# A change to a kernel

A Trainium2 kernel in raw Bass. Each change is traced through the code before it is run; then its result is given, and at the end why.

## The inputs

From the reference program:

~~~python
D_MODEL = 1024
BATCH = 1
SEQ = 512
DEPTH = 2
CHUNK = 64
N_MIXERS = 2
HEAD_SIZE = 64
N_HEADS = D_MODEL // HEAD_SIZE
D_FF = 4 * D_MODEL
CONV_WIDTH = 3
D_DECAY_LORA = 64
D_AAA_LORA = 64
D_MV_LORA = 32
D_GATE_LORA = 160
N_CONV_LAYERS = (DEPTH + 1) // 2
N_RWKV_LAYERS = DEPTH // 2
N_VRES = max(N_RWKV_LAYERS - 1, 0)
N_MOD = 6
NORM_EPS = 1e-6
GN_EPS = 64e-5
N_A_LAYERS = DEPTH // 2
N_B_LAYERS = DEPTH - N_A_LAYERS
GDN_HEADS = 8
GDN_DK = 128
GDN_DV = 128
GDN_KDIM = GDN_HEADS * GDN_DK
GDN_VDIM = GDN_HEADS * GDN_DV
QKV_DIM = 2 * GDN_KDIM + GDN_VDIM
GDN_PROJ_DIM = QKV_DIM + GDN_VDIM + 2 * GDN_HEADS
CONV_WIDTH_2 = 4
SB_HEADS = 8
SB_DH = D_MODEL // SB_HEADS
SB_DIM = SB_HEADS * SB_DH
Q_BLOCK = 128
D_FF_2 = -(-8 * D_MODEL // (3 * 256)) * 256
EPS = 1e-6
_drawn_inputs = setup_inputs
def setup_inputs(seed=0):
    out = dict(first_inputs(seed))
    for name, value in second_inputs(seed + 1).items():
        if name != "x":
            out[name + "_2"] = value
    return out
def setup_inputs(seed=0):
    import zlib
    import numpy as np
    out = dict(_drawn_inputs(seed))
    spreads = {}
    factors = {'rw_w1': 8.0,
     'rw_w2': 8.0,
     'rw_a0': 7.363,
     'rw_a1': 7.137,
     'rw_a2': 7.176,
     'rw_k_k': 2.97,
     'rw_ln_w': 7.011,
     'rw_ln_b': 8.0,
     'attn_norm_2': 5.245,
     'ffn_norm_2': 5.213,
     'gdn_o_gain_2': 8.0,
     'kv_norm_2': 24.507,
     'k_gain_2': 24.186,
     'sb_q_gain_2': 23.656}
    for name, (base, spread) in spreads.items():
        noise = np.random.default_rng([zlib.crc32(name.encode()), seed]).standard_normal(out[name].shape)
        drawn = base * np.exp(spread * noise) if base else spread * noise
        out[name] = __import__('jax').numpy.asarray(drawn.astype(out[name].dtype))
    for name, factor in factors.items():
        out[name] = (out[name] * factor).astype(out[name].dtype)
    return out
~~~

## The kernel

This version passes the check below. Parts that the changes do not touch are left out, as marked.

~~~python
from contextlib import ExitStack
import numpy as np
import concourse.bass as bass
from concourse import mybir
from concourse.alu_op_type import AluOpType as ALU
F32 = mybir.dt.float32
F32R = mybir.dt.float32r
ACT = mybir.ActivationFunctionType
SCRATCH = 4096
P = 128
T = 512
KT = 8
D = 1024
COLS = {}
def _cols():
    at = 0
# ... lines 17 to 20 left out
        COLS[name] = (at, n)
        at += n
    return at
NCOL = _cols()
# ... lines 25 to 32 left out
        parts.append(np.ascontiguousarray(np.broadcast_to(a, (P, a.shape[1])), dtype=np.float32))
# ... lines 34 to 91 left out
    def up(self, *step):
        self.n += 1
        if not self.final and step in self.value:
            raise ValueError(f"{self.handle.name} {step} counted twice")
        if self.final and self.value.get(step) != self.n:
            raise ValueError(f"{self.handle.name} {step} counted otherwise")
        self.value[step] = self.n
        return self.handle, 1
    def at(self, *step):
        return self.handle, (self.value[step] if self.final else 1)
# ... lines 102 to 105 left out
    def use(self, key, tally, *step, hold=False):
        while self.n % len(self.tiles) in self.held:
            self.n += 1
        i = self.n % len(self.tiles)
        self.n += 1
        if hold:
            self.held.add(i)
        if key in self.turn:
            raise ValueError(f"{key} planned twice")
        self.turn[key] = (i, self.last[i], tally)
        self.last[i] = (tally, step)
    def let_go(self, key):
        self.held.discard(self.turn[key][0])
    def tile(self, key):
        return self.tiles[self.turn[key][0]]
    def free(self, key):
        _, last, tally = self.turn[key]
        return last[0].at(*last[1]) if last else (tally.handle, 0)
class Nothing:
    def then_inc(self, sem, n):
        return self
# ... lines 127 to 133 left out
    def wait_ge(self, sem, value):
        pass
# ... lines 136 to 138 left out
    def wait_ge(self, sem, value):
        if self.reached.get(sem.name, 0) < value:
            self.reached[sem.name] = value
            self.e.wait_ge(sem, value)
# ... lines 143 to 161 left out
def build(nc, x, cols, crow, tab, w, lo2, out):
    ctx = ExitStack()
    with ctx:
        at = [SCRATCH + 128]
# ... lines 166 to 171 left out
        X = place("X", [P, KT, T], F32)
        hh_at = at[0]
        HH = place("HH", [P, KT, T], F32R)
        HL = place("HL", [P, KT, T], F32R)
# ... lines 176 to 183 left out
        CC = place("CC", [P, NCOL], F32)
        TB = place("TB", [P, NMAIN], F32)
        MOD = place("MOD", [P, 96], F32)
        ADA = place("ADA", [P, 4, 512], F32)
        EX = place("EX", [P, 512], F32)
        RST = place("RST", [P, T], F32)
        ACC = place("ACC", [P, T], F32)
        TMP = place("TMP", [P, 2, T], F32)
        SM = place("SM", [P, 64], F32)
        row_at = at[0]
        CROW = place("CROW", [P, D], F32)
# ... lines 195 to 200 stand in the diff
            a, n = COLS[name]
            assert i < n
            return CC[:, a + i:a + i + 1]
        EPS = {1e-6: 0, 64e-5: 1, 1e-12: 2}
        def eps_col(v):
            a, _ = TAB["eps"]
            return TB[:, a + EPS[v]:a + EPS[v] + 1]
# ... lines 208 to 210 left out
        def modcol(layer, which, k):
            a = 48 * layer + 8 * which + k
            return MOD[:, a:a + 1]
        PS = [ctx.enter_context(nc.psum_tensor(f"ps{i}", [P, 512], F32)) for i in range(8)]
        def semaphore(name):
            return ctx.enter_context(nc.semaphore(name))
        s_cols, s_row, s_tab = semaphore("s_cols"), semaphore("s_row"), semaphore("s_tab")
        s_x = [semaphore(f"s_x{i}") for i in range(4)]
        s_st = [semaphore(f"s_st{i}") for i in range(3)]
        s_ad = [semaphore(f"s_ad{i}") for i in range(8)]
# ... lines 221 to 225 left out
        mm, norm_mm = tally("dense_summed"), tally("norm_summed")
        scan_mm, gdn_mm, att_mm = tally("scan_summed"), tally("gdn_summed"), tally("att_summed")
        hi, half, out_act = tally("weight_high"), tally("input_high"), tally("out_activated")
        norm_act, square = tally("norm_activated"), tally("squared")
        scan_act, gdn_act, att_act = tally("scan_activated"), tally("gdn_activated"), tally("att_activated")
        lo, ada = tally("weight_low"), tally("modulation_summed")
        norm_vec, out_vec, res = tally("norm_vector"), tally("out_vector"), tally("residual_added")
        scan_vec, gdn_vec, att_vec = tally("scan_vector"), tally("gdn_vector"), tally("att_vector")
        took, scaled = tally("input_read"), tally("weight_scaled")
        sumsq, scan_pool, gdn_pool = tally("squares_added"), tally("scan_pool"), tally("gdn_pool")
        att_pool = tally("att_pool")
        sched = order()
        chunk = [pos for pos, (name, _) in enumerate(sched) if name != "ada"]
# ... lines 239 to 243 left out
        J = {"conv_in": runs("cin", 0, 12), "conv_out": runs("cout", 0, 4), "r": runs("rkv", 0, 4),
# ... lines 245 to 276 left out
        big, sml, tmp = Ring(PS[0:4]), Ring(PS[4:8]), Ring([TMP[:, 0, :], TMP[:, 1, :]])
# ... lines 278 to 280 left out
        def sync_load(e, pos):
            name, i = sched[pos]
            _, kt, c = STREAM[name]
            if pos >= 3:
                before, b = sched[pos - 3]
                if before == "ada":
                    e.wait_ge(*ada.at(2 * b + 1))
                else:
                    e.wait_ge(*lo.at(number[before, b]))
# ... lines 290 to 298 left out
        def vector_low(e, j, part=0, parts=1):
            pos = chunk[j]
            _, kt, c = shape(j)
            n = kt * c
            cut = slice(n * part // parts, n * (part + 1) // parts)
            e.wait_ge(*hi.at(j))
            o = e.tensor_tensor(WL[:, j % 3, cut], ST[:, pos % 3, cut], WH[:, j % 3, cut].bitcast(F32),
                                ALU.subtract)
            if part == parts - 1:
                o.then_inc(*lo.up(j))
        def scalar_take(e, key):
            for pos in take[key]:
                if sched[pos][0] != "ada":
                    scalar_high(e, number[sched[pos]])
        def vector_take(e, key):
            for pos in take[key]:
                name, i = sched[pos]
                if name == "ada":
                    vector_sums(e, pos, i)
                else:
                    if name == "lwa":
                        vector_scale(e, pos)
                    vector_low(e, number[sched[pos]])
        def vector_scale(e, pos):
            tile = ST[:, pos % 3, :].rearrange("p (k c) -> p k c", k=KT)
            e.wait_ge(*landed(pos))
            e.wait_ge(s_cols, 16)
            for c, n, tag in ((P, 1, "W"), (P + 64, 4, "A")):
                a = COLS["mu"][0] + 8 * n
                part = tile[:, :, c:c + 64]
                e.tensor_tensor(part, part, CC[:, a:a + 8][:, :, None].broadcast_to((P, KT, 64)),
                                ALU.mult).then_inc(*scaled.up(tag))
            e.wait_ge(*scaled.at("A"))
            e.tensor_tensor(tile[:, :, 0:P], tile[:, :, 0:P], tile[:, :, P:2 * P],
                            ALU.subtract).then_inc(*scaled.up("rest"))
        def halves(j):
            _, kt, c = shape(j)
# ... lines 336 to 342 stand in the diff
                                   scale=1.0, scalar=col("ada_b", f), op0=ALU.mult, op1=ALU.add,
                                   accum_out=MOD[:, f:f + 1]).then_inc(*ada.up(f))
        def vector_sums(e, pos, n):
# ... lines 346 to 352 stand in the diff
            e.wait_ge(s_cols, 16)
            e.wait_ge(*ada.at(a + 7))
            e.scalar_tensor_tensor(out=SM[:, s:s + 8], in0=MOD[:, a:a + 8], scalar=1.0, in1=CC[:, g:g + 8],
                                   op0=ALU.add, op1=ALU.mult).then_inc(*norm_vec.up(tag, "gain"))
        def plan_squares(tag):
            for k in range(1, KT):
                plan_square(tag, k)
        def plan_square(tag, k):
            if k == KT - 1 and tag != "final":
                tmp.use(("square", tag, k), norm_mm, tag)
# ... lines 363 to 366 left out
        def sums_of(tag):
            return EX if tag == "attn0" else ACC
        def scalar_square(e, tag, k):
            for t in squares_of(tag):
                scale = 1.0
                if t == "attn0":
                    scale = SM[:, 56 + k:57 + k]
# ... lines 374 to 376 left out
                e.activation(tmp.tile(("square", t, k)) if k else sums_of(t)[:, :], X[:, k, :], ACT.Square,
                             scale=scale).then_inc(*square.up(t, k))
# ... lines 379 to 388 left out
        def scalar_both(e):
            g = CC[:, COLS["final_g"][0]:COLS["final_g"][0] + 8]
            e.wait_ge(*norm_vec.at("both", "v"))
            e.activation(SM[:, 48:56], SM[:, 56:64], ACT.Ln).then_inc(*norm_act.up("both", "ln"))
            e.wait_ge(*norm_act.at("both", "ln"))
            e.activation(SM[:, 48:56], SM[:, 48:56], ACT.Exp, scale=-0.5).then_inc(*norm_act.up("both", "exp"))
        def vector_both(e):
            a, b = COLS["final_g"][0], COLS["attn_norm"][0]
            g, v, r, t = CC[:, a:a + 8], SM[:, 56:64], SM[:, 48:56], SM[:, 16:24]
            e.wait_ge(s_cols, 16)
            e.tensor_tensor(v, g, g, ALU.mult).then_inc(*norm_vec.up("both", "g2"))
            e.wait_ge(*norm_vec.at("both", "g2"))
            e.tensor_scalar(v, v, 1e-6, None, ALU.add).then_inc(*norm_vec.up("both", "v"))
            yield
            e.wait_ge(*norm_act.at("both", "exp"))
            e.tensor_tensor(t, r, r, ALU.mult).then_inc(*norm_vec.up("both", "r2"))
            e.wait_ge(*norm_vec.at("both", "r2"))
            e.tensor_tensor(t, t, v, ALU.mult).then_inc(*norm_vec.up("both", "r"))
            e.wait_ge(*norm_vec.at("both", "r"))
            e.tensor_scalar(t, t, -0.5, 1.5, ALU.mult, ALU.add).then_inc(*norm_vec.up("both", "s"))
            e.wait_ge(*norm_vec.at("both", "s"))
            e.tensor_tensor(t, t, r, ALU.mult).then_inc(*norm_vec.up("both", "rstd"))
            e.wait_ge(*norm_vec.at("both", "rstd"))
            e.tensor_tensor(v, v, t, ALU.mult).then_inc(*norm_vec.up("both", "root"))
            e.tensor_tensor(r, g, CC[:, b:b + 8], ALU.mult).then_inc(*norm_vec.up("both", "gain"))
            yield
        def plan_rms(tag):
            sml.use(("rms", tag), norm_vec, tag, "r")
            tmp.use(("rms", tag), norm_vec, tag, "rstd")
        def tensor_rms(e, tag, sums=ACC):
# ... lines 419 to 421 left out
            e.wait_ge(*sml.free(("rms", tag)))
            o = e.matmul(sml.tile(("rms", tag))[:, :], tb("ones"), sums[:, :], start=True, stop=last)
# ... lines 424 to 427 left out
            o.then_inc(*norm_mm.up(tag))
        def scalar_rsqrt(e, into, ps, scale, eps, step, *key):
            n = into.shape[0]
            e.activation(into, ps, ACT.Ln, scale=scale, bias=eps_col(eps)[0:n]).then_inc(*step.up(*key, "ln"))
            e.wait_ge(*step.at(*key, "ln"))
            e.activation(into, into, ACT.Exp, scale=-0.5).then_inc(*step.up(*key, "exp"))
        def vector_rsqrt(e, into, also, ps, scale, eps, step, *key):
# ... lines 435 to 440 left out
            e.scalar_tensor_tensor(out=into, in0=also, scalar=1.5, in1=into, op0=ALU.add,
                                   op1=ALU.mult).then_inc(*step.up(*key, "rstd"))
        def scalar_rms(e, tag, eps=1e-6):
            e.table("natural_log_exp_and_others")
            e.wait_ge(*norm_mm.at(tag))
            scalar_rsqrt(e, RST[:, :], sml.tile(("rms", tag))[:, :], 1.0 / D, eps, norm_act, tag)
        def vector_rms(e, tag, eps=1e-6):
            e.wait_ge(*norm_act.at(tag, "exp"))
# ... lines 449 to 457 left out
        def vector_split(e, tag, gcol, bcol, of=None, ks=range(KT)):
            def low(k):
                e.wait_ge(*half.at(tag, k))
                t = tmp.tile(("split", tag, k))
                if bcol:
                    e.scalar_tensor_tensor(out=HL[:, k, :], in0=t, scalar=bcol(k), in1=HH[:, k, :].bitcast(F32),
                                           op0=ALU.add, op1=ALU.subtract).then_inc(*norm_vec.up(tag, "lo", k))
                else:
                    e.tensor_tensor(HL[:, k, :], t, HH[:, k, :].bitcast(F32),
                                    ALU.subtract).then_inc(*norm_vec.up(tag, "lo", k))
            e.wait_ge(s_cols, 16)
            e.wait_ge(*norm_vec.at(of or tag, "rstd"))
            for k in ks:
                e.wait_ge(*tmp.free(("split", tag, k)))
                e.scalar_tensor_tensor(out=tmp.tile(("split", tag, k)), in0=X[:, k, :], scalar=gcol(k),
                                       in1=RST[:, :], op0=ALU.mult,
                                       op1=ALU.mult).then_inc(*norm_vec.up(tag, "t", k))
# ... lines 475 to 479 left out
        def scalar_split(e, tag, bcol, free, of=None, ks=range(KT)):
            if free and not of:
                e.wait_ge(*mm.at(*free))
            for k in ks:
# ... lines 484 to 486 left out
                e.activation(HH[:, k, :], tmp.tile(("split", tag, k)), ACT.Identity,
                             bias=bcol(k) if bcol else 0.0).then_inc(*half.up(tag, k))
# ... lines 489 to 515 left out
        def tensor_dense(e, tag, H, L, high, low, after=None, hooked=True, begun=(0,), norm=None, first=0):
            for n, j in enumerate(J[tag]):
# ... lines 518 to 520 left out
                e.wait_ge(*lo.at(j))
# ... lines 522 to 538 left out
        def vector_residual(e, tag, gcol, layer, which, then=None):
            for m, ks in residual_turns(tag, then):
# ... lines 541 to 546 left out
                if gcol:
                    e.wait_ge(*ada.at(48 * layer + 8 * which + m))
                    e.scalar_tensor_tensor(out=X[:, m, :], in0=ps[:, :], scalar=gcol(m), in1=X[:, m, :],
                                           op0=ALU.mult, op1=ALU.add).then_inc(*res.up(tag, m))
                else:
                    e.tensor_tensor(X[:, m, :], X[:, m, :], ps[:, :], ALU.add).then_inc(*res.up(tag, m))
                for k in ks[1]:
                    vector_low_input(e, then, k)
        def vector_low_input(e, tag, k):
            e.wait_ge(*half.at(tag, k))
            e.scalar_tensor_tensor(out=HL[:, k, :], in0=X[:, k, :], scalar=UNSCALED[tag](k),
                                   in1=HH[:, k, :].bitcast(F32), op0=ALU.mult,
                                   op1=ALU.subtract).then_inc(*norm_vec.up(tag, "lo", k))
        UNSCALED = {"ffn0": lambda k: col("ffn_norm", k), "ffn1": lambda k: col("ffn_norm", 8 + k),
                    "kv": lambda k: col("kv_norm", k), "attn1": lambda k: col("attn_norm", 8 + k)}
# ... lines 562 to 575 left out
                if squares or then:
                    e.wait_ge(*res.at(tag, m))
                if squares:
                    scalar_square(e, squares, m)
                for k in ks[1]:
                    scalar_high_input(e, then, k, mm.at(*before) if before else mm.at(tag, 7))
        def scalar_high_input(e, tag, k, free):
            e.wait_ge(*free)
# ... lines 584 to 589 stand in the diff
                for m in (2 * n, 2 * n + 1):
                    if m % 6 in (0, 2):
                        big.use(("conv_in", m), out_act, "conv_in", m)
                        tmp.use(("gate", m), out_vec, "u", m + 1)
                    elif m % 6 in (1, 3):
                        big.use(("conv_in", m), out_vec, "u", m)
                    else:
                        big.use(("conv_in", m), out_vec, "y", m)
            plan_residual("conv_out", "mlp0")
        def conv_high(k):
# ... lines 600 to 616 stand in the diff
        def scalar_conv(e):
            for k in range(KT):
                e.wait_ge(s_x[k // 2], 16)
# ... lines 620 to 631 stand in the diff
            scalar_high(e, 2)
            for n, j in enumerate(J["conv_in"]):
                scalar_take(e, ("take", j))
                for m in (2 * n, 2 * n + 1):
                    k = 2 * (m // 6) + m % 2
                    if m % 6 in (0, 2):
                        e.wait_ge(*mm.at("conv_in", m))
                        e.wait_ge(*tmp.free(("gate", m)))
                        e.activation(tmp.tile(("gate", m)), big.tile(("conv_in", m))[:, :],
# ... lines 641 to 689 stand in the diff
                for m in (2 * n, 2 * n + 1):
                    ps = big.tile(("conv_in", m))
                    f = m % 2 if m % 6 > 3 else m % 6 // 2
                    k = 2 * (m // 6) + f
                    e.wait_ge(*mm.at("conv_in", m))
                    if m % 6 in (1, 3):
                        e.wait_ge(*out_act.at("conv_in", m - 1))
                        e.wait_ge(*scan_pool.at("pad"))
# ... lines 698 to 704 left out
                        e.tensor_scalar(CV[:, f, :], U[:, f, 0:T], col("conv_w", k), None,
                                        ALU.mult).then_inc(*out_vec.up("c0", m))
                        for q in (1, 2):
                            e.wait_ge(*out_vec.at(f"c{q - 1}", m))
                            e.scalar_tensor_tensor(out=CV[:, f, :], in0=U[:, f, q:q + T],
                                                   scalar=col("conv_w", 8 * q + k), in1=CV[:, f, :], op0=ALU.mult,
                                                   op1=ALU.add).then_inc(*out_vec.up(f"c{q}", m))
                    elif m % 6 in (4, 5):
                        e.wait_ge(*out_vec.at("c2", 6 * (m // 6) + 1 + 2 * f))
                        e.tensor_tensor(CV[:, f, :], CV[:, f, :], ps[:, :],
                                        ALU.mult).then_inc(*out_vec.up("y", m))
                        e.wait_ge(*out_act.at("conv_hi", k))
                        e.tensor_tensor(GL[:, k, :], CV[:, f, :], GH[:, k, :].bitcast(F32),
# ... lines 718 to 727 stand in the diff
            for f in (KT + k, k):
                e.dma_start(W0[:, f, :], w["ada"][f // 2, :, D * (f % 2):D * (f % 2) + D]).then_inc(s_ad[k], 16)
        def plan_up(tag):
            for n, j in enumerate(J[tag]):
                plan_take(j)
                for m in (2 * n, 2 * n + 1):
                    big.use((tag, m), out_act, tag, "relu", m)
# ... lines 735 to 739 left out
        def scalar_up(e, tag, before):
            for n, j in enumerate(J[tag]):
                scalar_take(e, ("take", j))
                for m in (2 * n, 2 * n + 1):
# ... lines 744 to 751 left out
                    e.activation(GH[:, m, :], t, ACT.Identity).then_inc(*out_act.up(tag, "high", m))
        def vector_up(e, tag):
            for n, j in enumerate(J[tag]):
                vector_take(e, ("take", j))
                for m in (2 * n, 2 * n + 1):
                    e.wait_ge(*out_act.at(tag, "high", m))
                    e.tensor_tensor(GL[:, m, :], tmp.tile((tag, m)), GH[:, m, :].bitcast(F32),
                                    ALU.subtract).then_inc(*out_vec.up(tag, m))
# ... lines 760 to 765 left out
        def tensor_mlp(e, a):
            tensor_rms(e, f"mlp{a}")
            for g in range(2):
                tensor_dense(e, f"up{a}{g}", HH, HL, split_high(f"mlp{a}"), split_low(f"mlp{a}"))
                tensor_dense(e, f"down{a}{g}", GH, GL, up_high(f"up{a}{g}"), up_low(f"up{a}{g}"))
        def scalar_mlp(e, a, before, then):
# ... lines 772 to 774 left out
            scalar_split(e, f"mlp{a}", lambda k: modcol(a, 3, k), before)
# ... lines 776 to 778 left out
        def vector_mlp(e, a):
# ... lines 780 to 784 left out
            vector_split(e, f"mlp{a}", lambda k: SM[:, s + k:s + k + 1], lambda k: modcol(a, 3, k))
            for g in range(2):
                vector_up(e, f"up{a}{g}")
                next(both, None)
                vector_residual(e, f"down{a}{g}", lambda m: modcol(a, 5, m), a, 5)
# ... lines 790 to 799 left out
        def scalar_gate(e, tag, before, norm):
            for n, j in enumerate(J[tag]):
# ... lines 802 to 806 left out
                e.activation(t, t, ACT.Silu).then_inc(*out_act.up(tag, "silu", n))
                e.wait_ge(*out_vec.at(tag, "value", n))
                e.wait_ge(*mm.at(*before))
                e.activation(GH[:, n, :], t, ACT.Identity).then_inc(*out_act.up(tag, "high", n))
        def vector_gate(e, tag, norm):
            for n, j in enumerate(J[tag]):
                vector_take(e, ("take", j))
                if n == 0 and norm:
                    vector_rms(e, norm)
                    e.wait_ge(*norm_vec.at(norm, "rstd"))
# ... lines 817 to 821 left out
                e.wait_ge(*out_act.at(tag, "silu", n))
                e.tensor_tensor(t, t, RST[:, :], ALU.mult).then_inc(*out_vec.up(tag, "rescaled", n))
# ... lines 824 to 828 left out
                e.tensor_tensor(GL[:, n, :], t, GH[:, n, :].bitcast(F32),
                                ALU.subtract).then_inc(*out_vec.up(tag, "low", n))
# ... lines 831 to 888 left out
        def tensor_lora(e):
# ... lines 890 to 892 left out
            e.wait_ge(*lo.at(j))
            e.wait_ge(*big.free(("lora", 0)))
            for k in range(KT):
                e.wait_ge(*half.at("h", k))
# ... lines 897 to 900 left out
                e.wait_ge(*norm_vec.at("h", "lo", k))
# ... lines 902 to 907 left out
            e.wait_ge(*lo.at(j))
            for i in (2, 3):
                e.wait_ge(*big.free(("lora", i)))
            for k in range(KT):
                e.wait_ge(*half.at("mixG", k))
# ... lines 913 to 916 left out
                e.wait_ge(*norm_vec.at("mixG", "lo", k))
# ... lines 918 to 937 left out
        def scalar_projections(e):
# ... lines 939 to 941 left out
            for k in range(KT):
                e.wait_ge(*norm_vec.at("ht", k))
                e.activation(HT[:, k, 1:T + 1], tmp.tile(("ht", k)), ACT.Identity,
                             bias=modcol(1, 0, k)).then_inc(*half.up("ht", k))
                e.wait_ge(*half.at("ht", k))
                e.wait_ge(*scan_pool.at("first"))
                e.activation(PH[:, k, :], HT[:, k, :], ACT.Identity).then_inc(*half.up("h", k))
# ... lines 949 to 968 left out
        def vector_mix(e, tag, n):
            def low(k):
                e.wait_ge(*half.at("mix" + tag, k))
                if tag == "G":
                    e.wait_ge(*read("h", ("lora", 0), min(k + 1, KT - 1)))
                e.tensor_tensor(HL[:, k, :], tmp.tile(("split", "mix" + tag, k)), HH[:, k, :].bitcast(F32),
                                ALU.subtract).then_inc(*norm_vec.up("mix" + tag, "lo", k))
            for k in range(KT):
                e.wait_ge(*scan_pool.at("diff", k))
                e.wait_ge(*tmp.free(("split", "mix" + tag, k)))
                e.scalar_tensor_tensor(out=tmp.tile(("split", "mix" + tag, k)), in0=VV[:, k, :],
                                       scalar=col("mu", 8 * n + k), in1=HT[:, k, 1:T + 1], op0=ALU.mult,
                                       op1=ALU.add).then_inc(*norm_vec.up("mix" + tag, "t", k))
# ... lines 982 to 984 left out
        def vector_projections(e):
            vector_gain(e, "rwkv", 16, 1, 1, 24)
            vector_rms(e, "rwkv")
            e.wait_ge(*norm_vec.at("rwkv", "rstd"))
            def low(k):
                e.wait_ge(*half.at("h", k))
                e.tensor_tensor(PL[:, k, :], HT[:, k, :], PH[:, k, :].bitcast(F32),
                                ALU.subtract).then_inc(*norm_vec.up("h", "lo", k))
            for k in range(KT):
                e.wait_ge(*tmp.free(("ht", k)))
                e.scalar_tensor_tensor(out=tmp.tile(("ht", k)), in0=X[:, k, :], scalar=SM[:, 24 + k:25 + k],
                                       in1=RST[:, :], op0=ALU.mult, op1=ALU.mult).then_inc(*norm_vec.up("ht", k))
# ... lines 997 to 1011 left out
        def pool_projections(e):
            e.wait_ge(*mm.at("down01", 7))
            e.memset(HT[:, :, 0:1], 0.0).then_inc(*scan_pool.up("first"))
            e.wait_ge(*scan_pool.at("first"))
            for k in range(KT):
                e.wait_ge(*half.at("ht", k))
                e.tensor_tensor(VV[:, k, :], HT[:, k, 0:T], HT[:, k, 1:T + 1],
                                ALU.subtract).then_inc(*scan_pool.up("diff", k))
# ... lines 1020 to 1159 left out
        def tensor_pre(e, m):
# ... lines 1161 to 1181 left out
            for g in range(2):
                ps = prep_b.tile(("gb", m, g))
                e.wait_ge(*scan_vec.at("a", m))
                e.wait_ge(*scan_pool.at("b", m))
# ... lines 1186 to 1209 left out
                o = e.matmul(prep_b.tile(("at", m))[rows(hh), 64 * c:64 * c + 64], RI[b][rows(hh), c, 128:192],
                             tb("idk", rows(hh)), start=True, stop=True)
# ... lines 1212 to 1243 left out
        def scalar_pre(e, m):
# ... lines 1245 to 1249 left out
            e.activation(T0, pre_b(m).tile(("w", m))[:, :], ACT.Sigmoid,
                         bias=col("w0", m)).then_inc(*scan_act.up("sg", m))
            e.wait_ge(*scan_mm.at("a", m))
            e.activation(T5, pre_b(m).tile(("a", m))[:, :], ACT.Sigmoid,
                         bias=col("a0", m)).then_inc(*scan_act.up("ao", m))
# ... lines 1255 to 1276 left out
            e.activation(RH[b][:, :, 64:128], h64(prep_b.tile(("at", m))[:, :]),
                         ACT.Copy).then_inc(*scan_act.up("at", m))
# ... lines 1279 to 1356 left out
            e.tensor_tensor(TT[b][:, :, :], BG[b][:, :, 128:192], over(tb2("up"), 8),
                            ALU.mult).then_inc(*scan_vec.up("t00", m))
# ... lines 1359 to 1813 left out
        def tensor_project(e, h):
            for n, j in enumerate(J[f"gin{h}"]):
                wh, wl = halves(j)
                for r in (2 * n, 2 * n + 1):
                    ps, c0 = pro_b.tile(("raw", h, r)), P * (r % 2)
# ... lines 1819 to 2004 left out
        def scalar_head(e, h):
            S = SETS[h % 2]
            QK, VG, SQ, SK, WT, OT = S["qk"], S["v"], S["e"], S["w"], S["w"], S["e"]
# ... lines 2008 to 2124 left out
            e.tensor_tensor(TTh[:, :, :], AL[:, :, 64:128], bc(tg2("up")), ALU.mult).then_inc(*gdn_vec.up("t00", h))
# ... lines 2126 to 2278 left out
        def vector_out(e, k):
            e.wait_ge(*half.at("o", k))
            e.tensor_tensor(HL[:, k, :], OF[:, k, :], HH[:, k, :].bitcast(F32),
                            ALU.subtract).then_inc(*norm_vec.up("o", "lo", k))
            yield
        def vector_gdn(e):
# ... lines 2285 to 2303 left out
            e.wait_ge(*norm_vec.at("final", "rstd"))
# ... lines 2305 to 2310 left out
            e.tensor_copy(GC[:, 32:64], sml.tile(("betas",))[:, 0:32]).then_inc(*gdn_vec.up("betas"))
            e.tensor_copy(GC[:, 0:32], sml.tile(("gc",))[:, 0:32])
            e.tensor_copy(GC[:, 64:128], sml.tile(("gc",))[:, 64:128]).then_inc(*gdn_vec.up("columns"))
            e.wait_ge(*gdn_vec.at("columns"))
# ... lines 2315 to 2337 left out
        SQ = place("SQ", [P, 2, T], F32, ar_at + 49152)
# ... lines 2339 to 2341 left out
        NORMED = {"kk": (KS, "k_gain"), "qq": (QS, "q_gain")}
# ... lines 2343 to 2348 left out
        RCOL = MOD[:, 0:4]
# ... lines 2350 to 2381 left out
        def tensor_norm(e, tag, m):
            e.wait_ge(*att_act.at(tag, "square", m))
            e.wait_ge(*sml.free((tag, m)))
            e.matmul(sml.tile((tag, m))[:, :], tb("ones"), SQ[:, m % 2, :], start=True,
                     stop=True).then_inc(*att_mm.up(tag, m))
        def scalar_norm(e, tag, m):
# ... lines 2388 to 2392 left out
            e.activation(into, into, ACT.Exp, scale=-0.5).then_inc(*att_act.up(tag, m, "exp"))
# ... lines 2394 to 2398 left out
        def vector_norm(e, tag, m):
            into, rstd, s = NORMED[tag][0], SQ[:, m % 2, :], tmp.tile((tag, m))
            e.wait_ge(*att_act.at(tag, m, "exp"))
            e.tensor_tensor(s, s, rstd, ALU.mult).then_inc(*att_vec.up(tag, m, "r"))
# ... lines 2403 to 2406 left out
            e.scalar_tensor_tensor(out=rstd, in0=s, scalar=1.5, in1=rstd, op0=ALU.add,
                                   op1=ALU.mult).then_inc(*att_vec.up(tag, m, "rstd"))
            e.wait_ge(*att_vec.at(tag, m, "rstd"))
            e.tensor_tensor(into[:, m, :], into[:, m, :], rstd, ALU.mult).then_inc(*att_vec.up(tag, "normed", m))
# ... lines 2411 to 2425 left out
        def vector_normed(e, tag):
            into, gain = NORMED[tag]
            for n, j in enumerate(J[tag]):
                vector_take(e, ("take", j))
                for m in (2 * n, 2 * n + 1):
# ... lines 2431 to 2437 left out
                    e.tensor_scalar(into[:, m, :], big.tile((tag, m))[:, :], col(gain), None,
                                    ALU.mult).then_inc(*att_vec.up(tag, "gain", m))
# ... lines 2440 to 2466 left out
        def scalar_attend(e):
            for t in range(len(ATTEND) + 5):
# ... lines 2469 to 2474 left out
                for h, j in unit(t):
# ... lines 2476 to 2483 left out
                    e.activation(Z, ps[:, 0:w_], ACT.Identity, scale=SCALE).then_inc(*att_act.up("z", h, j))
                    if h > 3:
                        e.wait_ge(*att_mm.at("rest", h - 4, 0))
                    e.activation(L, ps[:, 0:w_], ACT.Abs, scale=SCALE).then_inc(*att_act.up("abs", h, j))
                    e.wait_ge(*att_act.at("abs", h, j))
                    e.activation(L, L, ACT.Exp, scale=-1.0).then_inc(*att_act.up("abs exp", h, j))
                    e.wait_ge(*att_act.at("abs exp", h, j))
                    e.activation(L, L, ACT.Ln, bias=1.0).then_inc(*att_act.up("ln", h, j))
                for h, j in unit(t - 5):
                    if j == 0:
                        e.wait_ge(*att_mm.at("o", h, 0))
                        e.activation(HH[:, h, :], out_b.tile(("o", h))[:, :], ACT.Copy).then_inc(*att_act.up("high", h))
        def vector_attend(e):
            for t in range(len(ATTEND) + 6):
# ... lines 2498 to 2521 left out
                for h, j in unit(t - 6):
                    if j == 0:
                        e.wait_ge(*att_act.at("high", h))
                        e.tensor_tensor(HL[:, h, :], out_b.tile(("o", h))[:, :], HH[:, h, :].bitcast(F32),
                                        ALU.subtract).then_inc(*att_vec.up("low", h))
# ... lines 2527 to 2530 left out
        def tensor_sb(e):
            tensor_dense(e, "kk", HH, HL, split_high("kv"), split_low("kv"),
                         lambda m: tensor_norm(e, "kk", m - 1) if m else None, norm="sb")
            for n, j in enumerate(J["vv"]):
                wh, wl = halves(j)
                e.wait_ge(*lo.at(j))
                for i in range(4 * n, 4 * n + 4):
                    ps, ts = big.tile(("vv", i)), slice(P * (i % 4), P * (i % 4) + P)
                    e.wait_ge(*big.free(("vv", i)))
                    if i == 0:
                        e.wait_ge(*norm_vec.at("sb", "rstd"))
                        e.wait_ge(*sml.free(("rcol",)))
# ... lines 2543 to 2560 left out
        def scalar_sb(e):
            scalar_normed(e, "kk")
            for n, j in enumerate(J["vv"]):
                scalar_take(e, ("take", j))
                for i in range(4 * n, 4 * n + 4):
# ... lines 2566 to 2572 left out
                    e.activation(VT[:, i % 4, 256 * n:256 * n + 256], big.tile(("vv", i))[:, 0:256], ACT.Identity,
                                 scale=RCOL[:, i % 4:i % 4 + 1]).then_inc(*out_act.up("vv", i))
# ... lines 2575 to 2578 left out
            e.wait_ge(*lo.at(number["so", 1]))
            scalar_attend(e)
            scalar_residual(e, "so", "ffn1", "ffn1")
        def vector_sb(e):
            vector_normed(e, "kk")
            for n, j in enumerate(J["vv"]):
                vector_take(e, ("take", j))
                if n == 0:
                    e.wait_ge(*att_mm.at("rcol"))
                    e.tensor_copy(RCOL, sml.tile(("rcol",))[:, 0:4]).then_inc(*att_vec.up("rcol"))
# ... lines 2589 to 2628 left out
        def scalar_program(e):
            e.dma_start(X[:, 0:2, :], x[:, 0:2, :]).then_inc(s_x[0], 16)
            e.dma_start(X[:, 4:6, :], x[:, 4:6, :]).then_inc(s_x[2], 16)
# ... lines 2632 to 2657 left out
        def sync_program(e):
            e.dma_start(X[:, 2:4, :], x[:, 2:4, :]).then_inc(s_x[1], 16)
            e.dma_start(X[:, 6:8, :], x[:, 6:8, :]).then_inc(s_x[3], 16)
            e.dma_start(CROW[:, :], crow).then_inc(s_row, 16)
            e.dma_start(CC[:, :], cols).then_inc(s_cols, 16)
# ... lines 2663 to 2666 left out
            for pos in range(3, len(sched)):
                if sched[pos] == ("lwa", 0):
                    e.wait_ge(*ada.at(95))
# ... lines 2670 to 2684 left out
            for m in range(KT):
                e.wait_ge(*res.at("dn11", m))
                e.dma_start(out[:, m, :], X[:, m, :]).then_inc(s_out, 16)
# ... lines 2688 to 2708 left out
def layout(inputs):
    def vec(a):
        return np.asarray(a).reshape(-1, P).T
    def chunks(a, c=256):
        a = np.asarray(a)
        k, n = a.shape
        return np.ascontiguousarray(a.reshape(k // P, P, n // c, c).transpose(2, 1, 0, 3)).reshape(n // c, P, -1)
# ... lines 2716 to 2719 left out
    g = {k: np.asarray(v) for k, v in inputs.items()}
    cols = {
        "c": vec(g["c"]), "norm_g": vec(g["norm_g"]), "final_g": vec(g["final_g"]), "ada_b": vec(g["ada_b"]),
        "conv_w": vec(g["conv_w"]), "mu": vec(g["rw_mu"]), "w0": vec(g["rw_w0"]), "a0": vec(g["rw_a0"]),
        "k_k": vec(g["rw_k_k"]), "k_a": vec(g["rw_k_a"]), "r_k": vec(g["rw_r_k"]), "ln_w": vec(g["rw_ln_w"]),
        "ln_b": vec(g["rw_ln_b"]), "attn_norm": vec(g["attn_norm_2"]), "ffn_norm": vec(g["ffn_norm_2"]),
        "kv_norm": vec(g["kv_norm_2"]), "gconv": vec(g["gdn_conv_w_2"]), "o_gain": vec(g["gdn_o_gain_2"]),
        "k_gain": vec(g["k_gain_2"]), "q_gain": vec(g["sb_q_gain_2"]), "a_log": rowpad(g["gdn_a_log_2"][0]),
# ... lines 2728 to 2734 stand in the diff
    parts = []
    for q in range(4):
        a, b = 256 * q, 256 * q + P
        for f in (a, b):
            parts += [cin[:, 1024 + f:1024 + f + P], cin[:, 2048 + f:2048 + f + P]]
        parts.append(cin[:, a:a + 256])
    rkv = g["rw_w_rkv"][0]
# ... lines 2742 to 2752 left out
    w = {
# ... lines 2754 to 2760 left out
        "ada": ada, "gu": cat(*[gu(a) for a in g["ffn_w_gu_2"]]), "dn": cat(*[m2(a, 11) for a in g["ffn_w_down_2"]]),
# ... lines 2762 to 2764 left out
    return {
        "x": g["x"][0].T.reshape(KT, P, T).transpose(1, 0, 2), "cols": packed, "tab": tables(),
        "lo2": lo2, "crow": np.broadcast_to(g["c"].reshape(1, D), (P, D)), **{"w_" + k: v for k, v in w.items()},
    }
def kernel(**inputs):
# ... lines 2770 to 2778 left out
    return np.ascontiguousarray(y.transpose(1, 0, 2).reshape(D, T).T).reshape(1, T, D)
~~~

## The check

Each version is built for the chip and then run in the instruction-level simulator with its race detector on. The run must end, and the outputs must be finite and agree with the reference within bounds. A version can fail by a data race, a semaphore race, a deadlock, NaN or inf, wrong values, a read of memory that it has not written, or a refusal by the build. The simulator fills memory that was never written with NaN and refuses most reads of bytes that still belong to an earlier tile.

## Change 1, to the kernel above

~~~diff
--- before.py
+++ after.py
@@ -195,6 +195,7 @@
         assert at[0] <= 229368, at[0]
         W0 = place("W0", [P, 16, D], F32, ar_at)
         HX = place("HX", [P, KT, T], F32, hh_at + 16384)
+        CSIL = EX[:, 0:KT]
         U = place("U", [P, 2, T + 2], F32, ar_at + 32768 + 16384)
         CV = place("CV", [P, 2, T], F32, ar_at + 32768 + 16384 + 8192)
         def col(name, i=0):
@@ -336,7 +337,7 @@
             return (WH[:, j % 3, 0:kt * c].rearrange("p (k c) -> p k c", k=kt),
                     WL[:, j % 3, 0:kt * c].rearrange("p (k c) -> p k c", k=kt))
         def modulation(e, f, tile, before):
-            d = f // KT % 2 if f < 2 * KT else f % 2
+            d = f % 2
             if before is not None:
                 e.wait_ge(*ada.at(before))
             e.tensor_tensor_reduce(out=ADA[:, 2 * d:2 * d + 2, :], in0=tile, in1=CROW[:, :].rearrange("p (a b) -> p a b", a=2),
@@ -346,7 +347,7 @@
             tile = ST[:, pos % 3, :].rearrange("p (f a b) -> p f a b", f=2, a=2)
             e.wait_ge(*landed(pos))
             for q in range(2):
-                modulation(e, 2 * n + q, tile[:, q], 2 * n + q - 2 if n > KT else (KT - 1, 2 * KT - 1)[q])
+                modulation(e, 2 * n + q, tile[:, q], 2 * n + q - 2)
         def vector_gain(e, tag, g0, layer, which, s):
             a = 48 * layer + 8 * which
             g = COLS["norm_g"][0] + g0
@@ -584,6 +585,8 @@
             e.activation(HH[:, k, :], X[:, k, :], ACT.Identity, scale=UNSCALED[tag](k)).then_inc(*half.up(tag, k))
         def plan_conv():
             plan_rms("conv")
+            for k in range(KT):
+                sml.use(("shift", k), norm_act, "shift", k)
             plan_split("conv")
             for n, j in enumerate(J["conv_in"]):
                 plan_take(j)
@@ -600,17 +603,28 @@
             return out_act.at("conv_hi", k)
         def conv_low(k):
             return out_vec.at("conv_lo", k)
+        def tensor_shift(e, k):
+            e.wait_ge(s_ad[k], 32)
+            e.wait_ge(*sml.free(("shift", k)))
+            for q in range(KT):
+                o = e.matmul(sml.tile(("shift", k))[:, 0:1], W0[:, k, P * q:P * q + P], CSIL[:, q:q + 1],
+                             start=(q == 0), stop=(q == KT - 1))
+            o.then_inc(*norm_mm.up("shift", k))
         def tensor_conv(e):
             e.wait_ge(s_tab, 16)
             e.wait_ge(*sml.free(("rms", "conv")))
             e.wait_ge(*norm_vec.at("conv", "sum", KT - 1))
             e.matmul(sml.tile(("rms", "conv"))[:, :], tb("ones"), ACC[:, :], start=True,
                      stop=True).then_inc(*norm_mm.up("conv"))
+            e.wait_ge(*norm_act.at("silu columns"))
+            tensor_shift(e, 0)
             high, low = split_high("conv"), split_low("conv")
             for n, ks in ((0, range(3)), (1, range(3)), (0, (3,)), (1, (3,)), (0, (4,)), (1, (4,)), (0, (5,)),
                           (1, (5,)), (0, (6,)), (1, (6,)), (0, (7,)), (1, (7,))):
-                e.wait_ge(*lo.at(J["conv_in"][n]))
                 for k in ks:
+                    if n == 0 and k + 1 < KT:
+                        tensor_shift(e, k + 1)
+                    e.wait_ge(*lo.at(J["conv_in"][n]))
                     tensor_group(e, "conv_in", n, [2 * n, 2 * n + 1], k, HH, HL, high, low)
             tensor_dense(e, "conv_in", HH, HL, high, low, first=2)
             tensor_dense(e, "conv_out", GH, GL, conv_high, conv_low)
@@ -620,12 +634,22 @@
                 e.activation(HX[:, k, :] if k else ACC[:, :], X[:, k, :], ACT.Square).then_inc(*square.up("conv", k))
             e.wait_ge(s_row, 16)
             e.activation(CROW[:, :], CROW[:, :], ACT.Silu).then_inc(*norm_act.up("silu"))
+            e.wait_ge(s_cols, 16)
+            c0 = COLS["c"][0]
+            e.activation(CSIL, CC[:, c0:c0 + KT], ACT.Silu).then_inc(*norm_act.up("silu columns"))
             scalar_rms(e, "conv")
             scalar_high(e, 0)
             for k in range(KT):
-                e.wait_ge(*scan_pool.at("xr", k))
-                e.wait_ge(*norm_vec.at("conv", "gain", k))
-                e.activation(HH[:, k, :], HX[:, k, :], ACT.Identity, scale=SM[:, 8 + k:9 + k],
+                g = col("norm_g", k)
+                e.wait_ge(*ada.at(KT + k))
+                e.activation(SM[:, 8 + k:9 + k], MOD[:, 8 + k:9 + k], ACT.Identity, scale=g,
+                             bias=g).then_inc(*norm_act.up("gain", k))
+                e.wait_ge(*norm_mm.at("shift", k))
+                e.activation(MOD[:, k:k + 1], sml.tile(("shift", k))[:, 0:1], ACT.Identity,
+                             bias=col("ada_b", k)).then_inc(*norm_act.up("shift", k))
+                e.wait_ge(*norm_act.at("shift", k))
+                e.wait_ge(*norm_vec.at("conv", "t", k))
+                e.activation(HH[:, k, :], tmp.tile(("split", "conv", k)), ACT.Identity,
                              bias=modcol(0, 0, k)).then_inc(*half.up("conv", k))
                 if k == 2:
                     scalar_high(e, 1)
@@ -641,49 +665,45 @@
                                      ACT.Copy).then_inc(*out_act.up("conv_in", m))
                     elif m % 6 in (4, 5):
                         e.wait_ge(*out_vec.at("y", m))
-                        e.wait_ge(*ada.at(KT - 1))
+                        e.wait_ge(*norm_mm.at("shift", KT - 1))
                         e.activation(GH[:, k, :], CV[:, m % 2, :], ACT.Identity).then_inc(*out_act.up("conv_hi", k))
             scalar_residual(e, "conv_out", "mlp0")
-        def vector_first(e, k, f):
+        def vector_first(e, k):
             e.wait_ge(*norm_act.at("silu"))
             e.wait_ge(s_cols, 16)
             e.wait_ge(s_ad[k], 32)
-            modulation(e, f, W0[:, f, :].rearrange("p (a b) -> p a b", a=2), f - 1 if k else None)
-        def vector_first_gain(e, k):
-            g = COLS["norm_g"][0] + k
-            e.wait_ge(*ada.at(k))
-            e.scalar_tensor_tensor(out=SM[:, 8 + k:9 + k], in0=MOD[:, 8 + k:9 + k], scalar=1.0, in1=CC[:, g:g + 1],
-                                   op0=ALU.add, op1=ALU.mult).then_inc(*norm_vec.up("conv", "gain", k))
+            modulation(e, KT + k, W0[:, KT + k, :].rearrange("p (a b) -> p a b", a=2), KT + k - 2 if k > 1 else None)
+        def vector_first_low(e, k):
+            e.wait_ge(*half.at("conv", k))
+            e.wait_ge(*norm_act.at("shift", k))
+            e.scalar_tensor_tensor(out=HL[:, k, :], in0=tmp.tile(("split", "conv", k)), scalar=modcol(0, 0, k),
+                                   in1=HH[:, k, :].bitcast(F32), op0=ALU.add,
+                                   op1=ALU.subtract).then_inc(*norm_vec.up("conv", "lo", k))
         def vector_conv(e):
             for k in range(1, KT):
                 e.wait_ge(*square.at("conv", k))
                 if k > 1:
                     e.wait_ge(*norm_vec.at("conv", "sum", k - 1))
                 e.tensor_tensor(ACC[:, :], ACC[:, :], HX[:, k, :], ALU.add).then_inc(*norm_vec.up("conv", "sum", k))
-            vector_first(e, 0, KT)
-            vector_first(e, 0, 0)
-            vector_first_gain(e, 0)
+            vector_first(e, 0)
             vector_rms(e, "conv")
-            vector_first(e, 1, KT + 1)
-            vector_low(e, 0)
+            vector_first(e, 1)
+            e.wait_ge(*norm_vec.at("conv", "rstd"))
             for k in range(KT):
-                t = tmp.tile(("split", "conv", k))
                 e.wait_ge(*tmp.free(("split", "conv", k)))
-                e.wait_ge(*scan_pool.at("xr", k))
-                e.wait_ge(*norm_vec.at("conv", "gain", k))
-                e.tensor_scalar(t, HX[:, k, :], SM[:, 8 + k:9 + k], modcol(0, 0, k), ALU.mult,
-                                ALU.add).then_inc(*norm_vec.up("conv", "t", k))
-                if 0 < k < KT - 1:
-                    vector_first(e, k + 1, KT + k + 1)
-                e.wait_ge(*half.at("conv", k))
-                e.wait_ge(*norm_vec.at("conv", "t", k))
-                e.tensor_tensor(HL[:, k, :], t, HH[:, k, :].bitcast(F32),
-                                ALU.subtract).then_inc(*norm_vec.up("conv", "lo", k))
-                if k < KT - 1:
-                    vector_first(e, k + 1, k + 1)
-                    vector_first_gain(e, k + 1)
-                if k == 2:
+                e.wait_ge(*norm_act.at("gain", k))
+                e.scalar_tensor_tensor(out=tmp.tile(("split", "conv", k)), in0=X[:, k, :], scalar=SM[:, 8 + k:9 + k],
+                                       in1=RST[:, :], op0=ALU.mult,
+                                       op1=ALU.mult).then_inc(*norm_vec.up("conv", "t", k))
+                if k == 0:
+                    vector_low(e, 0)
+                else:
+                    vector_first_low(e, k - 1)
+                if k == 3:
                     vector_low(e, 1)
+                if k + 2 < KT:
+                    vector_first(e, k + 2)
+            vector_first_low(e, KT - 1)
             vector_low(e, 2)
             for n, j in enumerate(J["conv_in"]):
                 vector_take(e, ("take", j))
@@ -718,10 +738,7 @@
                                         ALU.subtract).then_inc(*out_vec.up("conv_lo", k))
             vector_residual(e, "conv_out", lambda m: modcol(0, 2, m), 0, 2)
         def pool_conv(e):
-            e.wait_ge(*norm_vec.at("conv", "rstd"))
-            for k in range(KT):
-                e.tensor_tensor(HX[:, k, :], X[:, k, :], RST[:, :], ALU.mult).then_inc(*scan_pool.up("xr", k))
-            e.wait_ge(*ada.at(KT - 1))
+            e.wait_ge(*ada.at(2 * KT - 1))
             e.memset(U[:, :, 0:2], 0.0).then_inc(*scan_pool.up("pad"))
             pool_squares(e, "mlp0")
         def load_first(e, k):
@@ -2728,7 +2745,8 @@
         "dt_bias": rowpad(g["gdn_dt_bias_2"][0]),
     }
     packed = np.concatenate([cols[n] for n in COLS], axis=1).astype(np.float32, copy=False)
-    ada = g["ada_w"].transpose(0, 2, 1).reshape(48, 2, P, D).transpose(0, 2, 1, 3).reshape(48, P, 2 * D)
+    ada = g["ada_w"].transpose(0, 2, 1).reshape(48, 2, P, D).transpose(0, 2, 1, 3).reshape(48, P, 2 * D).copy()
+    ada[0:4] = g["ada_w"][0][:, 0:D].reshape(KT, P, 4, 2, P).transpose(2, 1, 3, 0, 4).reshape(4, P, 2 * D)
     def cat(*a):
         return np.concatenate(a, axis=0)
     cin = g["conv_w_in"][0]
~~~

### Trace

1. Hunks in order.
- `CSIL = EX[:, 0:KT]`: a view of 8 fp32 columns of EX; no new space.
- `modulation`: ADA slot `d = f % 2` for every f.
- `vector_sums`: the earlier-sum wait becomes `2 * n + q - 2`.
- `plan_conv`: eight `("shift", k)` turns in `sml` (PS4 to PS7), released by `norm_act ("shift", k)`.
- `tensor_shift` and `tensor_conv`: eight fp32 matmuls per k, W0 and CSIL into column 0 of a bank, counted in `norm_mm`.
- `scalar_conv`: Silu of the c columns; gains into SM 8..15; shifts into MOD 0..7; HH from the tmp tile.
- The GH write waits for `norm_mm shift 7` in place of `ada 7`.
- `vector_first`, `vector_first_low`, `vector_conv`: only the scale sums f=8..15; t = X·gain·RST; HL delayed by one trip.
- `pool_conv`: the `xr` products go; the pad waits for `ada 15`.
- `layout`: blocks 0..3 of `ada` relaid.

2. Does the relaid weight give the right product? `reshape(KT, P, 4, 2, P).transpose(2, 1, 3, 0, 4)` puts input 128q+p, output 256a+128b+c at block a, row p, column 1024b+128q+c. `load_first` copies `w["ada"][f // 2, :, D * (f % 2):...]` to `W0[:, f, :]`, so for f=k, W0[p,k,128q+c] = w[128q+p, 128k+c]. The slice `P * q:P * q + P` is a stationary operand with K=p, M=c. `vec(g["c"])` puts c[128q+p] at [p,q]. A matmul computes lhsT.T @ rhs, so summing q=0..7 gives output 128k+c in partition c. `col("ada_b", k)` has that layout. Blocks 4..7, for f=8..15, keep the row form used by `modulation`. The values agree.

3. Who writes CSIL before its read? Scalar waits `s_cols`, writes Silu and counts `"silu columns"`; tensor waits for it before `tensor_shift(e, 0)`. CSIL is fp32 SBUF, as is W0, and the outputs are fp32 PSUM in one bank: legal operands. The printed later writer of EX is the `attn0` square on scalar, after scalar has waited for every `norm_mm shift k`. Other early uses of EX, if any, are in left-out lines; none is printed.

4. PSUM slots. `rms conv` takes PS4; shifts 0..7 take 5,6,7,4,5,6,7,4. Shift 3 waits for the release of rms, `norm_vec conv r`, computed after scalar's Ln read. Shift 4 waits for `norm_act shift 0`; shift 7 waits for shift 3. Each bank has one open group, `start` at q=0 and `stop` at 7, and the count is on the last matmul. The Trainium skill's PSUM page says two engines on one bank and quadrant collide; scalar's read of bank 5 ends before shift 4 writes it. Dense groups use PS0 to PS3. Eight extra turns leave the ring position unchanged modulo 4. No collision.

5. Can the new order stall?
- Start: tensor finishes the rms matmul, waits for `silu columns`, which scalar issues before `scalar_rms`, then shift 0 needs only DMA and that count. Vector runs f=8, rms, f=9, with no dependence on shifts.
- k=0: scalar gets `ada 8`, gain 0, shift 0, then waits for t0. Vector t0 waits for gain 0, which comes earlier. Tensor issues shift 1 before waiting for lo 0; vector issues lo 0 right after t0, and `scalar_high(e, 0)` precedes the loop.
- k=1: scalar needs `ada 9` and shift 1, both available. Vector t1 then HL 0, which group 0 needs.
- k=3: shift 3 is issued at n=0, k=2, before group 2. Tensor then waits for lo of chunk 1. Vector reaches it in trip 3 after t3 (gain 3, from `ada 11` at the end of trip 1) and HL 2; `scalar_high(e, 1)` follows HH 2. It closes.
- k=4: scalar needs shift 4, issued after n=1's groups 0..2, whose inputs are all done by vector trip 3.
- k=7: shift 7 precedes group (0,6); HL 7 comes after the vector loop. `scalar_high(e, 2)` and lo of chunk 2 follow.
No cycle in the printed lines.

6. Is a tmp tile overwritten early? rms takes tile 0, split 0 tile 1, split 1 tile 0, split 2 tile 1. `plan_split` is left out; `vector_split` and the old loop both end a tile's life at `lo`. Vector t2 comes after HL 0 is issued in trip 1, and HL 0 waits for `half conv 0`, scalar's read. If the release is lo 0, t2 waits for it to complete. In trip 7, t7 comes after HL 5. `vector_first_low` needs t k, reached through scalar's wait for `norm_vec.at("conv", "t", k)` before half k.

7. Are gain and shift columns ordered? Gain: `g*MOD + g` equals (1+scale)·g; scalar waits for `ada KT+k`, and vector waits for `norm_act gain k`. MOD[:,k] is written by scalar, waited for through `norm_act shift k` before scalar's bias read and vector's scalar read. HH is t+shift rounded, HL is (t+shift)−HH: consistent.

8. HX shares bytes with HL: hh_at+16384, since HH is 8·512·4 = 16384 bytes. HX now holds only squares. Their last read is sum 7, which the rms matmul waits for; HL writes follow rstd. Dropping `xr` removes later HX use. X is read by vector after scalar's squares, which waited for `s_x`; the rstd chain carries that order.

9. W0 aliases. U at +49152 covers W0 rows 12 and part of 13; CV at +57344 covers row 14. Pool's pad now waits for `ada 15`, and vector writes U and CV only after `pad`. The GH write waits for shift 7, covering tensor reads of rows 0..7. The old `ada 7` also covered rows 8..15; scalar has waited for `ada 15` before gain 7, so that cover remains. GL follows `conv_hi`. Closed.

10. ADA slots: f=8, 9 use 0 and 1; f=10 waits for 8; f=15 waits for 13. Then `vector_sums`: the old branch at n == KT marks n=8 as the first, f=16 waiting for 14 and 17 for 15. Those keys exist. The keys ada 0..7 vanish; printed remaining waits use 8·which with which at least 2, or a+7 with a≥16, or 95. A left-out wait on `ada 0..7` or `scan_pool xr` cannot be seen.

11. Repeated keys: `("gain", k)` and `("shift", k)` in `norm_act`, `("shift", k)` in `norm_mm` each occur once in printed lines, each tally moved by one engine. No double count.

12. Nothing printed fails. The riskiest access is the GH write over W0 rows still being read by the tensor engine, closed by `e.wait_ge(*norm_mm.at("shift", KT - 1))` together with scalar's earlier `ada.at(KT + k)`. The forecast is a pass, with left-out uses of EX and of the removed keys as the residual doubt.

Verdict before the run: it passes the check (chance of passing: 82 in 100).

### Result

The version passed the check. It also gave the right result on a Trainium2 chip.

## Why change 1 passed

A near version failed with a data race:

~~~text
PsumBankConflict: PSUM bank conflict (core 0): PE WRITE(ps5) and the earlier Activation READ(ps5) both use PSUM bank 5, partitions 0-31, and nothing orders them: the earlier instruction is Activation instruction #18 and engine PE is only synchronized with Activation instructions through #13.
Prior Instruction I-725 : ACT Activation wait:S[norm_summed]>=2 out=[dt.float32@MOD_59_set:[[96, 128], [1, 1]]] in=[dt.float32@ps5_set:[[512, 128], [1, 1]], dt.float32@CC_57_set+48:[[413, 128], [1, 1]], 1, 0] func=ActivationFunctionType.Identity  update:S[norm_activated]++1
[cut]
~~~

From that version to this one:

~~~diff
--- before.py
+++ after.py
@@ -586,5 +586,6 @@
         def plan_conv():
             plan_rms("conv")
-            sml.use(("shift",), norm_act, "shift", KT - 1)
+            for k in range(KT):
+                sml.use(("shift", k), norm_act, "shift", k)
             plan_split("conv")
             for n, j in enumerate(J["conv_in"]):
@@ -605,6 +606,7 @@
         def tensor_shift(e, k):
             e.wait_ge(s_ad[k], 32)
+            e.wait_ge(*sml.free(("shift", k)))
             for q in range(KT):
-                o = e.matmul(sml.tile(("shift",))[:, k:k + 1], W0[:, k, P * q:P * q + P], CSIL[:, q:q + 1],
+                o = e.matmul(sml.tile(("shift", k))[:, 0:1], W0[:, k, P * q:P * q + P], CSIL[:, q:q + 1],
                              start=(q == 0), stop=(q == KT - 1))
             o.then_inc(*norm_mm.up("shift", k))
@@ -616,5 +618,4 @@
                      stop=True).then_inc(*norm_mm.up("conv"))
             e.wait_ge(*norm_act.at("silu columns"))
-            e.wait_ge(*sml.free(("shift",)))
             tensor_shift(e, 0)
             high, low = split_high("conv"), split_low("conv")
@@ -645,5 +646,5 @@
                              bias=g).then_inc(*norm_act.up("gain", k))
                 e.wait_ge(*norm_mm.at("shift", k))
-                e.activation(MOD[:, k:k + 1], sml.tile(("shift",))[:, k:k + 1], ACT.Identity,
+                e.activation(MOD[:, k:k + 1], sml.tile(("shift", k))[:, 0:1], ACT.Identity,
                              bias=col("ada_b", k)).then_inc(*norm_act.up("shift", k))
                 e.wait_ge(*norm_act.at("shift", k))
~~~

The rule comes from the Trainium skill's PSUM page: TensorE writing and ScalarE reading one bank and quadrant at once collide, even at disjoint columns.

The easiest place to break was the bank that receives the shift columns. Each `tensor_shift` writes a bank that scalar then reads into `MOD[:, k:k + 1]`, while tensor moves on to the next shift.

The near version planned one turn, `("shift",)`, and wrote column k of the same tile. Its message names ps5: the Activation read into `MOD`, waiting for `S[norm_summed]>=2` (rms is count 1, shift 0 count 2), against a later PE write. That write is likely shift 1, whose instruction the printed part of the message does not name; PE was synchronized with Activation only through #13, the read being #18. The columns differ, the bank is the same.

Here `sml.use(("shift", k), norm_act, "shift", k)` gives shifts 0 to 7 the banks 5, 6, 7, 4, 5, 6, 7, 4. `e.wait_ge(*sml.free(("shift", k)))` makes shift 4 wait for `norm_act shift 0`, and shift 3 for the rms release on PS4. So no PE write meets an unfinished read of its bank. The version passed the simulator and gave the right result on the chip.

The trace in hindsight. The forecast was right. Step 4 decided it: the bank sequence 5, 6, 7, 4, 5, 6, 7, 4 and the releases recount correctly. Step 10 is false where it says "printed remaining waits use 8·which with which at least 2, or a+7 with a≥16, or 95": `sync_load` also waits for `ada.at(2 * b + 1)`, scalar for `ada.at(KT + k)` and pool for `ada.at(2 * KT - 1)`. None of these asks for `ada` 0 to 7, so its conclusion stands. Step 6 rests on the left-out `plan_split`; steps 9 and 12 rest on the left-out placement of `GH`. The pass settles the doubts about removed keys and about left-out uses of `EX` for this build; the chip's right result agrees.

To carry over. When a change makes several matmul groups hand results one by one to ScalarE, check the bank of each group, not its column, and find the wait that orders each later TensorE write behind the earlier read of that bank.
